# Re-spacing of the sample-attention schedule (key pages, softmax, values, gating, carries) so that halves and pairs overlap across their boundaries

A Trainium2 kernel in raw Bass, reviewed for correctness before it was run.

## The reference

~~~python
import math
import jax
import jax.numpy as jnp
from jax import lax
import numpy as np
D_MODEL = 2048
BATCH = 1
SEQ = 512
DEPTH = 2
DEC_BATCH = 8
DEC_SEQ = 8
PAST_LEN = 2048
PAGE_SIZE = 128
N_MIXERS = 2
NORM_EPS = 1e-6
DA_HEAD_DIM = 128
DA_V_DIM = 2 * DA_HEAD_DIM
DA_HEADS = D_MODEL // DA_V_DIM
DA_QK_WIDTH = DA_HEADS * 2 * DA_HEAD_DIM
DA_WIDTH = DA_HEADS * DA_V_DIM
DA_LAYER_INDEX = 1
LAMBDA_INIT = 0.8 - 0.6 * math.exp(-0.3 * (DA_LAYER_INDEX - 1))
Q_BLOCK = 128
RET_HEADS = 8
RET_K_DIM = D_MODEL // RET_HEADS
RET_V_DIM = 2 * RET_K_DIM
RET_QK_WIDTH = RET_HEADS * RET_K_DIM
RET_WIDTH = RET_HEADS * RET_V_DIM
RET_CHUNK = 128
ROPE_BASE = 10000.0
kernel_name = 'hybrid_diffattn_retention_step'
def rms_norm(x, w):
    xf = x.astype(jnp.float32)
    y = xf * lax.rsqrt(jnp.mean(xf * xf, axis=-1, keepdims=True) + NORM_EPS)
    return (y * w.astype(jnp.float32)).astype(x.dtype)
def head_rms_norm(x):
    return x * lax.rsqrt(jnp.mean(x * x, axis=-1, keepdims=True) + NORM_EPS)
def alibi_slopes():
    return jnp.exp2(-8.0 * jnp.arange(1, DA_HEADS + 1, dtype=jnp.float32) / DA_HEADS)
def retention_log_decay():
    return jnp.log1p(-jnp.exp2(-5.0 - jnp.arange(RET_HEADS, dtype=jnp.float32)))
def rotate(x, pos):
    half = x.shape[-1] // 2
    inv_freq = 1.0 / (ROPE_BASE ** jnp.linspace(0.0, 1.0, half, dtype=jnp.float32))
    ang = pos.astype(jnp.float32)[:, None] * inv_freq[None, :]
    cos = jnp.cos(ang)[None, :, None, :]
    sin = jnp.sin(ang)[None, :, None, :]
    xf = x.astype(jnp.float32)
    x1, x2 = xf[..., :half], xf[..., half:]
    return jnp.concatenate([x1 * cos - x2 * sin, x1 * sin + x2 * cos], axis=-1)
def diff_lambda(lq1, lk1, lq2, lk2):
    f = jnp.float32
    return (jnp.exp(jnp.sum(lq1.astype(f) * lk1.astype(f)))
            - jnp.exp(jnp.sum(lq2.astype(f) * lk2.astype(f))) + LAMBDA_INIT)
def diff_attn_project(h, w_in):
    b, s, _ = h.shape
    proj = h @ w_in
    q = proj[..., :DA_QK_WIDTH].reshape(b, s, DA_HEADS, 2, DA_HEAD_DIM)
    k = proj[..., DA_QK_WIDTH:2 * DA_QK_WIDTH].reshape(b, s, DA_HEADS, 2, DA_HEAD_DIM)
    v = proj[..., 2 * DA_QK_WIDTH:2 * DA_QK_WIDTH + DA_WIDTH].reshape(b, s, DA_HEADS, DA_V_DIM)
    g = proj[..., 2 * DA_QK_WIDTH + DA_WIDTH:]
    return q, k, v, g
def diff_attn_prompt(q, k, v, lam, slopes):
    b, s, nh, _, d = q.shape
    nb = s // Q_BLOCK
    scale = d ** -0.5
    qb = q.reshape(b, nb, Q_BLOCK, nh, 2, d).transpose(1, 0, 2, 3, 4, 5)
    pos_k = jnp.arange(s, dtype=jnp.int32)
    def block(args):
        q_blk, blk = args
        pos_q = blk * Q_BLOCK + jnp.arange(Q_BLOCK, dtype=jnp.int32)
        dist = (pos_q[:, None] - pos_k[None, :]).astype(jnp.float32)
        sc = jnp.einsum('bqhcd,bkhcd->bchqk', q_blk, k).astype(jnp.float32) * scale
        sc = sc - slopes[:, None, None] * dist[None]
        sc = jnp.where(dist >= 0, sc, -jnp.inf)
        p = jax.nn.softmax(sc, axis=-1)
        p = p[:, 0] - lam * p[:, 1]
        return jnp.einsum('bhqk,bkhe->bqhe', p.astype(v.dtype), v)
    o = lax.map(block, (qb, jnp.arange(nb, dtype=jnp.int32)))
    return o.transpose(1, 0, 2, 3, 4).reshape(b, s, nh, -1)
def diff_attn_sample(q, k_new, v_new, cache_k, cache_v, page_table, lam, slopes):
    db, t, nh, _, d = q.shape
    past = page_table.shape[1] * cache_k.shape[1]
    scale = d ** -0.5
    kp = cache_k[page_table].reshape(db, past, nh, 2, d)
    vp = cache_v[page_table].reshape(db, past, nh, -1)
    pos_q = past + jnp.arange(t, dtype=jnp.int32)
    pos_k = jnp.arange(past + t, dtype=jnp.int32)
    dist = (pos_q[:, None] - pos_k[None, :]).astype(jnp.float32)
    s_past = jnp.einsum('bqhcd,bkhcd->bchqk', q, kp)
    s_new = jnp.einsum('bqhcd,bkhcd->bchqk', q, k_new)
    sc = jnp.concatenate([s_past, s_new], axis=-1).astype(jnp.float32) * scale
    sc = sc - slopes[:, None, None] * dist[None]
    sc = jnp.where(dist >= 0, sc, -jnp.inf)
    p = jax.nn.softmax(sc, axis=-1)
    p = (p[:, 0] - lam * p[:, 1]).astype(v_new.dtype)
    return (jnp.einsum('bhqk,bkhe->bqhe', p[..., :past], vp)
            + jnp.einsum('bhqk,bkhe->bqhe', p[..., past:], v_new))
def diff_attn_output(o, g, subln_w, w_out):
    b, s = o.shape[:2]
    of = head_rms_norm(o.astype(jnp.float32)) * subln_w.astype(jnp.float32) * (1.0 - LAMBDA_INIT)
    gated = of.reshape(b, s, DA_WIDTH).astype(g.dtype) * jax.nn.silu(g)
    return gated @ w_out
def ret_project(h, w_in, pos):
    b, s, _ = h.shape
    proj = h @ w_in
    q = rotate(proj[..., :RET_QK_WIDTH].reshape(b, s, RET_HEADS, RET_K_DIM), pos)
    k = rotate(proj[..., RET_QK_WIDTH:2 * RET_QK_WIDTH].reshape(b, s, RET_HEADS, RET_K_DIM), pos) * (RET_K_DIM ** -0.5)
    v = proj[..., 2 * RET_QK_WIDTH:2 * RET_QK_WIDTH + RET_WIDTH].reshape(b, s, RET_HEADS, RET_V_DIM).astype(jnp.float32)
    g = proj[..., 2 * RET_QK_WIDTH + RET_WIDTH:]
    return q.transpose(0, 2, 1, 3), k.transpose(0, 2, 1, 3), v.transpose(0, 2, 1, 3), g
def retention_chunk(s_prev, q, k, v, log_g):
    c = q.shape[2]
    idx = jnp.arange(c, dtype=jnp.float32)
    diff = idx[:, None] - idx[None, :]
    decay = jnp.where(diff >= 0, jnp.exp(log_g[:, None, None] * jnp.maximum(diff, 0.0)), 0.0)
    scores = jnp.einsum('bhid,bhjd->bhij', q, k) * decay
    o = (jnp.einsum('bhij,bhje->bhie', scores, v)
         + jnp.einsum('bhid,bhde->bhie', q, s_prev) * jnp.exp(log_g[:, None] * (idx + 1.0))[:, :, None])
    k_dec = k * jnp.exp(log_g[:, None] * (c - 1.0 - idx))[:, :, None]
    s_new = jnp.exp(log_g * c)[:, None, None] * s_prev + jnp.einsum('bhjd,bhje->bhde', k_dec, v)
    return s_new, o
def retention_prompt(q, k, v, log_g):
    b, nh, s, dk = q.shape
    dv = v.shape[-1]
    nc = s // RET_CHUNK
    def chunks(t):
        return t.reshape(b, nh, nc, RET_CHUNK, t.shape[-1]).transpose(2, 0, 1, 3, 4)
    def step(state, xs):
        qc, kc, vc = xs
        return retention_chunk(state, qc, kc, vc, log_g)
    s0 = jnp.zeros((b, nh, dk, dv), jnp.float32)
    s_fin, oc = lax.scan(step, s0, (chunks(q), chunks(k), chunks(v)))
    o = oc.transpose(1, 2, 0, 3, 4).reshape(b, nh, s, dv)
    return o, s_fin
def ret_output(o, g, w_out):
    b, _, s, _ = o.shape
    on = head_rms_norm(o).transpose(0, 2, 1, 3).reshape(b, s, RET_WIDTH)
    return (on.astype(g.dtype) * jax.nn.silu(g)) @ w_out
def setup_inputs(seed: int = 0) -> dict:
    key = jax.random.key(seed)
    ks = jax.random.split(key, 20)
    f = jnp.float32
    n_pages = PAST_LEN // PAGE_SIZE
    n_used = DEC_BATCH * n_pages
    n_phys = n_used + (n_used + 3) // 4
    in_attn = 2 * DA_QK_WIDTH + 2 * DA_WIDTH
    in_ret = 2 * RET_QK_WIDTH + 2 * RET_WIDTH
    def gain(k, n):
        return 1.0 + 0.05 * jax.random.normal(k, (n,), f)
    page_table = jax.random.permutation(ks[5], n_phys)[:n_used].reshape(DEC_BATCH, n_pages).astype(jnp.int32)
    return {
        'x_prompt': jax.random.normal(ks[0], (BATCH, SEQ, D_MODEL), f),
        'x_sample': jax.random.normal(ks[1], (DEC_BATCH, DEC_SEQ, D_MODEL), f),
        'cache_k': jax.random.normal(ks[2], (n_phys, PAGE_SIZE, DA_HEADS, 2 * DA_HEAD_DIM), f),
        'cache_v': jax.random.normal(ks[3], (n_phys, PAGE_SIZE, DA_HEADS, DA_V_DIM), f),
        'page_table': page_table,
        'state_ret': 0.5 * jax.random.normal(ks[4], (DEC_BATCH, RET_HEADS, RET_K_DIM, RET_V_DIM), f),
        'norm_pre_attn': gain(ks[6], D_MODEL),
        'w_in_attn': jax.random.normal(ks[7], (D_MODEL, in_attn), f) * D_MODEL ** -0.5,
        'lambda_q1': 0.1 * jax.random.normal(ks[8], (DA_HEAD_DIM,), f),
        'lambda_k1': 0.1 * jax.random.normal(ks[9], (DA_HEAD_DIM,), f),
        'lambda_q2': 0.1 * jax.random.normal(ks[10], (DA_HEAD_DIM,), f),
        'lambda_k2': 0.1 * jax.random.normal(ks[11], (DA_HEAD_DIM,), f),
        'subln_w_attn': gain(ks[12], DA_V_DIM),
        'w_out_attn': jax.random.normal(ks[13], (DA_WIDTH, D_MODEL), f) * DA_WIDTH ** -0.5,
        'norm_post_attn': gain(ks[14], D_MODEL),
        'norm_pre_ret': gain(ks[15], D_MODEL),
        'w_in_ret': jax.random.normal(ks[16], (D_MODEL, in_ret), f) * D_MODEL ** -0.5,
        'w_out_ret': jax.random.normal(ks[17], (RET_WIDTH, D_MODEL), f) * RET_WIDTH ** -0.5,
        'norm_post_ret': gain(ks[18], D_MODEL),
    }
def reference(x_prompt, x_sample, cache_k, cache_v, page_table, state_ret,
              norm_pre_attn, w_in_attn, lambda_q1, lambda_k1, lambda_q2, lambda_k2,
              subln_w_attn, w_out_attn, norm_post_attn,
              norm_pre_ret, w_in_ret, w_out_ret, norm_post_ret):
    slopes = alibi_slopes()
    lam = diff_lambda(lambda_q1, lambda_k1, lambda_q2, lambda_k2)
    log_g = retention_log_decay()
    pos_prompt = jnp.arange(SEQ, dtype=jnp.int32)
    pos_sample = PAST_LEN + jnp.arange(DEC_SEQ, dtype=jnp.int32)
    y_prompt, y_sample = x_prompt, x_sample
    for layer in range(DEPTH):
        if layer % N_MIXERS == 0:
            hp = rms_norm(y_prompt, norm_pre_attn)
            hs = rms_norm(y_sample, norm_pre_attn)
            qp, kp, vp, gp = diff_attn_project(hp, w_in_attn)
            qs, ks_, vs, gs = diff_attn_project(hs, w_in_attn)
            op = diff_attn_prompt(qp, kp, vp, lam, slopes)
            osm = diff_attn_sample(qs, ks_, vs, cache_k, cache_v, page_table, lam, slopes)
            y_prompt = y_prompt + rms_norm(diff_attn_output(op, gp, subln_w_attn, w_out_attn), norm_post_attn)
            y_sample = y_sample + rms_norm(diff_attn_output(osm, gs, subln_w_attn, w_out_attn), norm_post_attn)
            k_prompt = kp.reshape(kp.shape[0], kp.shape[1], DA_HEADS, 2 * DA_HEAD_DIM)
            v_prompt = vp
            k_sample = ks_.reshape(ks_.shape[0], ks_.shape[1], DA_HEADS, 2 * DA_HEAD_DIM)
            v_sample = vs
        else:
            hp = rms_norm(y_prompt, norm_pre_ret)
            hs = rms_norm(y_sample, norm_pre_ret)
            qp, kp, vp, gp = ret_project(hp, w_in_ret, pos_prompt)
            qs, ks_, vs, gs = ret_project(hs, w_in_ret, pos_sample)
            op, sp = retention_prompt(qp, kp, vp, log_g)
            ss, osm = retention_chunk(state_ret.astype(jnp.float32), qs, ks_, vs, log_g)
            y_prompt = y_prompt + rms_norm(ret_output(op, gp, w_out_ret), norm_post_ret)
            y_sample = y_sample + rms_norm(ret_output(osm, gs, w_out_ret), norm_post_ret)
            ret_state_prompt = sp.astype(state_ret.dtype)
            ret_state_sample = ss.astype(state_ret.dtype)
    return (y_prompt, y_sample, k_prompt, v_prompt, ret_state_prompt, k_sample, v_sample, ret_state_sample)
_drawn_inputs = setup_inputs
def setup_inputs(seed=0):
    import zlib
    import numpy as np
    out = dict(_drawn_inputs(seed))
    spreads = {}
    factors = {}
    for name, (base, spread) in spreads.items():
        noise = np.random.default_rng([zlib.crc32(name.encode()), seed]).standard_normal(out[name].shape)
        drawn = base * np.exp(spread * noise) if base else spread * noise
        out[name] = jnp.asarray(drawn.astype(out[name].dtype))
    for name, factor in factors.items():
        out[name] = (out[name] * factor).astype(out[name].dtype)
    return out
~~~

## The kernel before

This version passed the check below.

Parts that the change does not touch are left out, as marked.

~~~python
import concourse.bass as bass
from concourse import mybir
from contextlib import ExitStack
import itertools
import math
import numpy as np
D = 2048
SEQ = 512
NB, NQ = 8, 8
SMP = NB * NQ
T = SEQ + SMP
HALF = T // 2
EARLY = 256
PAST, PAGE = 2048, 128
PAGES = PAST // PAGE
HEADS = 8
EPS = 1e-6
LAMBDA_INIT = 0.8 - 0.6 * math.exp(-0.3 * 0)
SCALE = 128 ** -0.5
KT = D // 128
CH = 4
NCH = KT // CH
TILES = [(t, min(128, T - 128 * t)) for t in range(5)]
MASKED = -1e30
HC = 128 + 128 + 64 + 64 + 2 + 1 + 2
KRING, VRING = 4, 8
GROUP = 4
NGROUP = PAGES // GROUP
BATCH = 4
NPICK = 2 * 8 + 2 + 2 * BATCH
HALF_SLOTS = 128
def shape_tables():
# ... lines 33 to 42 left out
    pick = (out_head[:, None] == np.arange(2)[None]).repeat(NQ, 1) * np.tile(out_tok[:, None] == np.arange(NQ)[None], (1, 2))
# ... lines 44 to 54 left out
    where = np.concatenate([np.arange(SEQ), PAST + np.tile(np.arange(NQ), NB)]).astype(f)
# ... lines 56 to 80 left out
def adds(s):
# ... lines 82 to 168 left out
    raise KeyError(k)
def natural_bank(what, j, **_):
    return 7 if what == "r" else 5 - j % 2
class Segment:
    def __init__(self, stages, first=0):
        for s in stages:
            s.a.setdefault("g", first)
        self.stages = stages
class Projections:
# ... lines 178 to 196 left out
    def load(self, n):
        return [Stage("load_w", slot=n % 2, **self.chunks[n])] if n < len(self.chunks) else []
    def tile(self):
        n, i, after, a = self.tiles[self.at]
        self.at += 1
        users = [self.drains[a["cb"], b] for b, _, _ in a["pieces"] if (a["cb"], b) in self.drains]
        self.last = Stage("project", drained=max(users, key=lambda u: u[0])[1] if users else None, **a)
        out = [self.last]
        if i == 2 and n + 1 < len(self.chunks):
            out += [Stage("split_w", slot=(n + 1) % 2)] + self.load(n + 3)
        for cb, kinds in after:
            out.append(Stage("evacuate", cb=cb, pieces=a["pieces"], **kinds))
            for b, _, _ in a["pieces"]:
                self.drains[cb, b] = (self.at, out[-1])
        return out
def project_step(out, proj, inserts):
    for i in range(32):
        out += inserts.get(i, []) + proj.tile()
    assert not any(i > 31 for i in inserts)
def prompt_stages(hp, qb, late=0):
    at = {-2 if qb else 0: "scores", 1: "p_exp", 4: "p_mix", 9: "p_transpose", 13: "pv", 18: "o_norm", 22 + late: "o_transpose", 24 + late: "store_gated"}
    return {i: [Stage(k, hp=hp, qb=qb)] for i, k in at.items()}
def page_slot(k):
    return 2 + k * 7 // 2
class SampleAttention:
    def __init__(self):
        self.pages = [(a, q, bl, p) for a in range(HEADS // 2) for q in range(2) for bl in range(BATCH) for p in range(PAGES)]
        self.values = [(a, q, bl, p) for a in range(HEADS // 2) for q in range(2) for bl in range(BATCH) for p in range(PAGES)]
        self.k_loads, self.v_loads = 0, 0
        self.page_of, self.qk_of, self.value_of, self.mix_of = {}, {}, {}, None
    def load_k(self):
        n = self.k_loads
        if n >= len(self.pages):
            return []
        self.k_loads += 1
        a, q, bl, p = self.pages[n]
        return [Stage("load_k", n=n, pair=a, b=BATCH * q + bl, p=p, freed=self.page_of.get(n - KRING))]
    def load_v(self):
        n = self.v_loads
        if n >= len(self.values):
            return []
        self.v_loads += 1
        a, q, bl, p = self.values[n]
        return [Stage("load_v", n=n, pair=a, b=BATCH * q + bl, p=p, freed=self.value_of.get((n - VRING) // GROUP))]
    def keys(self, h):
        at = {}
        def put(t, *s):
            at.setdefault(t, []).extend(s)
        slot = lambda n: page_slot(n // 2)
        placed = Stage("place_q", pair=h // 2, q=h % 2)
        put(0, placed)
        units = NGROUP * BATCH
        for u in range(units):
            for pp in range(GROUP):
                n = (h * units + u) * GROUP + pp
                page = Stage("page", n=n, u=u, pp=pp, freed=self.qk_of.get(h * units + u - 2))
                self.page_of[n] = page
                if pp == 0 and u:
                    put(slot(u * GROUP + pp), *self.scores(h, u - 1, placed))
                put(slot(u * GROUP + pp), page, *self.load_k())
        put(page_slot(2 * units), *self.scores(h, units - 1, placed))
        put(28, Stage("soft_new", pair=h // 2, q=h % 2))
        put(118, Stage("soft_max", pair=h // 2, q=h % 2))
        put(120, Stage("soft_exp"))
        put(125, Stage("soft_norm"))
        return at
    def scores(self, h, u, placed):
        bl, kg = divmod(u, NGROUP)
        n = (h * NGROUP * BATCH + u) * GROUP
        qk = Stage("qk", u=u, bl=bl, kg=kg, placed=placed, turned=self.page_of[n + GROUP - 1])
        self.qk_of[h * NGROUP * BATCH + u] = qk
        return [qk] + ([Stage("row_scores", bl=bl)] if kg == NGROUP - 1 else [])
    def outputs(self, h):
        at = {}
        def put(t, *s):
            at.setdefault(t, []).extend(s)
        turned = [Stage("e_transpose", n=n) for n in range(NGROUP)]
        for n in range(NGROUP):
            put(7 if n < 2 else 11, turned[n])
        turned.append(Stage("e_new"))
        put(14, turned[-1])
        for m in range(BATCH * NGROUP):
            bl, i = divmod(m, NGROUP)
            t = page_slot(2 * m + 4)
            value = Stage("value", m=h * BATCH * NGROUP + m, bl=bl, i=i, pair=h // 2, turned=turned)
            self.value_of[h * BATCH * NGROUP + m] = value
            put(t, value)
            for c in range(GROUP):
                put(t, *self.load_v())
            if i == NGROUP - 1:
                put(t + 2, Stage("o_copy", after=value, freed=self.mix_of))
                self.mix_of = Stage("mix", b=BATCH * (h % 2) + bl)
                put(t + 5, self.mix_of)
        if h % 2:
            put(127, Stage("sample_sq"))
        return at
def merge(*ds):
    out = {}
    for d in ds:
        for i, s in d.items():
            out.setdefault(i, []).extend(s)
    return out
def sample_slots(att, halves):
    at = {}
    for j, h in enumerate(halves):
        mine = {}
        if h is None:
            continue
        if h == 0:
            mine = merge(mine, {-10: [x for _ in range(KRING) for x in att.load_k()],
                                100: [x for _ in range(VRING) for x in att.load_v()]})
        if h % 2 == 0 and h < HEADS:
            mine = merge(mine, {10: [Stage("load_bias_sample", pair=h // 2)]})
        if 0 < h <= HEADS:
            mine = merge(mine, att.outputs(h - 1))
        if h < HEADS:
            mine = merge(mine, att.keys(h))
        if h >= 3 and h % 2:
            mine = merge(mine, {20: [Stage("sample_gate", pair=(h - 3) // 2)], 22: [Stage("store_sample", pair=(h - 3) // 2)]})
        at = merge(at, {HALF_SLOTS * j + t: x for t, x in mine.items()})
    return at
def prompt_head(head, base, late=0):
    at = {}
    for qb in range(4):
        for t, x in prompt_stages(head % 2, qb, 0 if qb else late).items():
            for y in x:
                y.a["head"] = head
            at = merge(at, {base + 21 * qb + t: x})
    return at
NATURAL_SLOTS = ((1, (93, 100, 107), "k", 0), (3, (130, 137, 144), "k", 1), (4, (163, 163, 172), "v", 0), (6, (226, 226, 235), "v", 1))
STEP_ORDER = ((0, "q"), (0, "k"), (1, "q"), (1, "k"), (0, "v"), (0, "g"), (1, "v"), (1, "g"))
def attention_pair(att, proj, pair):
    at = {}
    for s, t, kind, hh in NATURAL_SLOTS:
        for j, slot in enumerate(t):
            at = merge(at, {slot: [Stage("natural", what=kind, hh=hh, j=j)]}, {slot + 2: [Stage("store_natural", what=kind, hh=hh, j=j)]})
    if pair:
        at = merge(prompt_head(2 * pair - 1, page_slot(0)), at)
    else:
        at = merge(at, {2: [Stage("load_consts")], 90: [Stage("lambda_dot")], 95: [Stage("lambda_exp")], 100: [Stage("row_tables")]})
    at = merge(at, prompt_head(2 * pair, HALF_SLOTS + page_slot(10), 7), sample_slots(att, (2 * pair - 1 if pair else None, 2 * pair)),
               {150: [Stage("load_bias_prompt", head=2 * pair)], 248: [Stage("load_bias_prompt", head=2 * pair + 1)]})
    if pair == HEADS // 2 - 1:
        for part, t in enumerate((232, 240)):
            at = merge(at, {t: [load_gated_attention(part)]}, {t + 10 + k: [split_gated_attention(part, 4 * part + k)] for k in range(4)})
    out = []
    for t in range(2 * HALF_SLOTS):
        if t == HALF_SLOTS:
            out.append(Stage("carry", what="qk"))
        out += at.pop(t, []) + proj.tile()
    for t in sorted(at):
        out += at.pop(t)
    out.append(Stage("carry", what="vg"))
    return out
def load_gated_attention(part, after=None):
    return Stage("load_x", part=part, kt=4 * part, row=4 * part, width=SEQ if part == 3 else T, layer=0, after=after)
def split_gated_attention(part, kt):
    return Stage("split_x", part=part, kt=kt, width=SEQ if part == 3 else T)
def attention_tail(att, proj):
    pairs = HEADS // 2
    at = merge(prompt_head(HEADS - 1, page_slot(0)), sample_slots(att, (2 * pairs - 1, 2 * pairs)))
    at = merge(at, {44: [load_gated_attention(2, proj.last)], 98: [load_gated_attention(3, proj.last)]})
    for k in range(8):
        at = merge(at, {108 + 3 * k: [split_gated_attention(2 + k // 4, 8 + k)]})
    for n in range(128):
        at = merge(at, {n: proj.tile()})
    for n in range(40):
        at = merge(at, {136 + n * 11 // 4: proj.tile()})
    out = []
    for t in range(2 * HALF_SLOTS):
        out += at.pop(t, [])
    assert not at
    for n in range(24):
        out += proj.tile()
    out.append(Stage("sample_gate", pair=pairs - 1))
    out += [Stage("split_s", kt=12 + k, k=k) for k in range(4)]
    out.append(Stage("relay_loads"))
    loads = norm_loads(1)
    for n in range(64):
        out += proj.tile()
# ... lines 377 to 423 left out
def layer_one(proj):
# ... lines 425 to 446 left out
    for t in range(first + 4 * 128 + 64):
        out += at.pop(t, [])
        if t in tiles:
            for x in proj.tile():
# ... lines 451 to 482 left out
def norm_before(proj):
# ... lines 484 to 489 left out
    for t in range(2 * 32):
        out += at[t]() if t in at else []
        out += proj.tile()
    return out
def norm_between(proj):
# ... lines 495 to 501 left out
    for t in range(2 * 32):
        out += at[t]() if t in at else []
        out += proj.tile()
    return out
def norm_last(first):
    at = {first + 16 * s + 19: [Stage("y_sq", s=s, scaled=True)] for s in range(6)}
    squares = [[Stage("y_sq", s=s, lo=lo, hi=hi, scaled=True) for s in (6, 7)] for lo, hi in ((0, EARLY), (EARLY, T))]
# ... lines 509 to 552 left out
        for s, span in order:
            proj.step("in1", columns[s], rows, xs, span=span, after_sums=span is not None, kind="qkvvgg"[s] + "r", hh=s % 2)
    for part in range(4):
        order = [(s, None) for s in range(8)]
        if part == 3:
            order[6:8] = [(6 + n, (n, lo, hi)) for lo, hi in ((0, EARLY), (EARLY, T)) for n in range(2)]
        for s, span in order:
            proj.step("out1", s * 256, [8 * part, 8 * part + 4], xs[8 * (part % 2):8 * (part % 2) + 8], span=span, kind="+" if part else "y",
                      hh=s, layer=1)
    return proj
def plan():
    att = SampleAttention()
    pairs = HEADS // 2
    proj = plan_projections()
    segs = [Segment(norm_before(proj)),
            Segment([Stage("relay_area"), Stage("load_tables")]),
            *[Segment(attention_pair(att, proj, i), first=i) for i in range(pairs)]]
    segs += [Segment(attention_tail(att, proj), first=pairs),
             Segment(norm_between(proj)),
             Segment([Stage("relay_area"), Stage("load_rope")]),
             Segment(layer_one(proj)),
             ]
    stages = [s for seg in segs for s in seg.stages]
    names, total = {}, {}
    for s in stages:
        for name, n in adds(s).items():
            total[name] = total.get(name, 0) + n
            names[name] = n
        s.upto = dict(total)
    return stages, sorted(names)
def hybrid_step_kernel(nc, x_prompt, x_sample, cache_k, cache_v, page_table, state_ret, norm_pre_attn, w_in_attn,
                       lambda_q1, lambda_k1, lambda_q2, lambda_k2, subln_w_attn, w_out_attn, norm_post_attn,
                       norm_pre_ret, w_in_ret, w_out_ret, norm_post_ret,
                       y_prompt, y_sample, k_prompt, v_prompt, ret_state_prompt, k_sample, v_sample, ret_state_sample):
    f32, f32r, i32 = mybir.dt.float32, mybir.dt.float32r, mybir.dt.int32
    ALU, ACT, AX = mybir.AluOpType, mybir.ActivationFunctionType, mybir.AxisListType
    MUL, ADD, SUB, MAX = ALU.mult, ALU.add, ALU.subtract, ALU.max
# ... lines 590 to 593 left out
    gated0_d = nc.dram_tensor("gated_attention", (D, T), f32, kind="Internal").ap()
    gated1_d = nc.dram_tensor("gated_retention", (2 * D, T), f32, kind="Internal").ap()
    x1_d = nc.dram_tensor("x_between_layers", (T, D), f32, kind="Internal").ap()
# ... lines 597 to 601 left out
    LAST_PAGE = ck.shape[0] - 1
# ... lines 603 to 612 left out
    with ctx:
        def sb(name, shape, dt=f32):
            return ctx.enter_context(nc.sbuf_tensor(name, shape, dt))
        XH, XL = sb("XH", [128, KT, T], f32r), sb("XL", [128, KT, T], f32r)
        WR = sb("WR", [128, 2, CH, 256])
        WH, WL = sb("WH", [128, 2, CH, 256], f32r), sb("WL", [128, 2, CH, 256], f32r)
# ... lines 619 to 626 left out
        AREA = 31900
# ... lines 628 to 692 left out
        low, high = [ctx.enter_context(nc.psum_tensor(n, [128, 4, 512], f32)) for n in ("low_banks", "high_banks")]
        bank = [(low, high)[i // 4][:, i % 4, :] for i in range(8)]
        sem = {n: ctx.enter_context(nc.semaphore(n)) for n in sem_names}
        const_in = ctx.enter_context(nc.semaphore("const_in"))
        page_table_clamped = ctx.enter_context(nc.semaphore("page_table_clamped"))
        page_table_in = ctx.enter_context(nc.semaphore("page_table_in"))
        eye_in = ctx.enter_context(nc.semaphore("eye_in"))
        rows_in = ctx.enter_context(nc.semaphore("rows_in"))
        rope_in = ctx.enter_context(nc.semaphore("rope_in"))
        setup_done = ctx.enter_context(nc.semaphore("setup_done"))
        lam_exp = ctx.enter_context(nc.semaphore("lam_exp"))
        lam_dot = ctx.enter_context(nc.semaphore("lam_dot"))
        starts_done = ctx.enter_context(nc.semaphore("starts_done"))
        chain_sem = {e: ctx.enter_context(nc.semaphore(f"{e}_order")) for e in ("dve", "act", "pool")}
        def start_of(name):
            return 16 if name.endswith("_out") or "_out" in name else 1
        DMA_NAMES = {n for n in sem_names if "_in" in n or "_out" in n}
        START = {n: (16 if n in DMA_NAMES else 1) for n in sem_names}
# ... lines 711 to 743 left out
        PE_NAMES = [n for n in sem_names if n.startswith("full") or n in
                    ("w_used", "proj0_full", "y_full", "y_sums", "xt_full", "pv_done", "qk_done")]
        SP_NAMES = [n for n in sem_names if "_in" in n]
        ACT_NAMES = [n for n in sem_names if "_out" in n] + ["w_hi", "exp_ready", "e_rows", "pv_drained", "y_sq", "y_scaled", "x_sq", "x_scaled_act", "x_hi",
                                                            "proj0_drained", "proj1_drained"]
        POOL_NAMES = ["o_rstd", "s_rstd", "y_rstd", "x_rstd", "x_weighed"]
        DVE_NAMES = [n for n in sem_names if n not in PE_NAMES + SP_NAMES + ACT_NAMES + POOL_NAMES]
        block = ctx.enter_context(nc.Block())
        @block.sync
        def _(sp):
# ... lines 754 to 792 left out
            def load_bias_sample(g, pair):
                sp.wait_ge(sem["rows_ready"], c.before("rows_ready"))
                sp.dma_start(pair_row[:], bias_pairs_d[pair]).then_inc(sem["bias_sample_in"], 16)
            def load_tables(g):
                sp.wait_ge(page_table_clamped, 1)
                sp.dma_start(dist_past[:], rows_d[:, 0:PAGES * 32]).then_inc(rows_in, 16)
                sp.dma_start(picks[:], rows_d[:, PAGES * 32:PAGES * 32 + NPICK]).then_inc(rows_in, 16)
            def load_bias_prompt(g, head):
                sp.wait_ge(sem["drained5"], c.before("drained5"))
                sp.dma_start(bH[:], bias_prompt_d[head]
                             ).then_inc(sem["bias_prompt_in"], 16)
# ... lines 804 to 809 left out
            def load_state(g, b):
                sp.wait_ge(sem["state_out"], c.before("state_out"))
                sp.dma_start(Sin[:, b, :].rearrange("p (e v) -> p e v", e=2), st_in[g + b * HEADS]).then_inc(sem["state_in"], 16)
            def load_x_tile(g, t, stage):
                R = TILES[t][1]
# ... lines 815 to 824 left out
        def _(pe):
# ... lines 826 to 832 left out
            def tr(out, a, n=128):
                return nc.tensor.matmul(out, a, ident[0:n, 0:n], start=True, stop=True, is_transpose=True, skip_group_check=True)
            def project(g, slot, k, cb, kt, opens, new_chunk, new_x, after_sums, pieces, start, stop, full, drained):
                if new_chunk:
                    pe.wait_ge(sem["w_lo"], c.before("w_lo"))
# ... lines 838 to 841 left out
                if opens and drained is not None:
                    pe.wait_ge(sem[f"proj{cb}_drained"], c.after(drained, f"proj{cb}_drained"))
                w = slice(cb * 128, cb * 128 + 128)
                for n, (a, x) in enumerate(((WH, XH), (WH, XL), (WL, XH))):
# ... lines 846 to 848 left out
                if full:
                    last.then_inc(sem[full], 1)
            def scores(g, hp, qb, head):
                n = (qb + 1) * 128
                for d in ("proj0_drained", "proj1_drained"):
                    pe.wait_ge(sem[d], c.before(d))
                for cc in range(2):
                    pe.wait_ge(sem[f"drained{4 + cc}"], c.before(f"drained{4 + cc}"))
                    mm(bank[4 + cc][:, 0:n], qT[hp][:, cc, qb * 128:(qb + 1) * 128], kT[hp][:, cc, 0:n]
                       ).then_inc(sem[f"full{4 + cc}"], 1)
            def free(n):
                pe.wait_ge(sem[f"drained{n}"], c.before(f"drained{n}"))
            def p_transpose(g, hp, qb, head):
                pe.wait_ge(sem["p_ready"], c.before("p_ready"))
                free(4)
                for k in range(qb + 1):
                    last = tr(bank[4][:, k * 128:(k + 1) * 128], sc[:, 0, k * 128:(k + 1) * 128])
                last.then_inc(sem["full4"], 1)
            def pv(g, hp, qb, head):
                pe.wait_ge(sem["drained4"], c.before("drained4"))
                free(5)
                for k in range(qb + 1):
                    last = mm(bank[5][:, 0:256], pT[:, k * 128:(k + 1) * 128], vn[hp][:, k, :], start=k == 0, stop=k == qb)
                last.then_inc(sem["full5"], 1)
            def o_transpose(g, hp, qb, head):
                pe.wait_ge(sem["o_normed"], c.before("o_normed"))
                free(4)
                for e in range(2):
                    last = tr(bank[4][:, e * 128:(e + 1) * 128], oP[:, e * 128:(e + 1) * 128])
                last.then_inc(sem["full4"], 1)
            def natural(g, what, hh, j):
                for d in ("proj0_drained", "proj1_drained"):
                    pe.wait_ge(sem[d], c.before(d))
# ... lines 882 to 889 left out
            def place_q(g, pair, q):
# ... lines 891 to 897 left out
                last.then_inc(sem["full4"], 1)
            def qk(g, u, bl, kg, placed, turned):
                pe.wait_ge(sem["k_turned"], c.after(turned, "k_turned"))
                pe.wait_ge(sem["drained4"], c.after(placed, "drained4"))
                pe.wait_ge(sem["s_drained"], c.before("s_drained"))
                for d in range(4):
# ... lines 904 to 911 left out
                    last = mm(bank[5][32 * j:32 * j + 32, 0:SMP], qS[:, j, 32 * q:32 * q + 32], kS[:, j, :])
                last.then_inc(sem["full5"], 1)
            def e_transpose(g, n):
                b = 4 + n % 2
                pe.wait_ge(sem["e_normed"], c.before("e_normed"))
                free(b)
                for p in range(GROUP):
                    last = tr(bank[b][:, p * 128:(p + 1) * 128], sS[:, (n * GROUP + p) * 128:(n * GROUP + p + 1) * 128])
                last.then_inc(sem[f"full{b}"], 1)
            def e_new_(g):
                free(5)
                tr(bank[5][0:SMP, 0:128], sN[:]).then_inc(sem["full5"], 1)
            def value(g, m, bl, i, pair, turned):
                mine = lambda a: a.rearrange("k (m b) -> k m b", b=BATCH)[:, :, bl]
                if i == 0:
                    pe.wait_ge(sem["drained4"], c.after(turned[2], "drained4"))
                    pe.wait_ge(sem["drained5"], c.after(turned[4], "drained5"))
                    pe.wait_ge(sem["pv_drained"], c.before("pv_drained"))
                pe.wait_ge(sem[f"v_in{m % 2}"], START[f"v_in{m % 2}"] + 16 * GROUP * (m // 2 + 1))
                for cc in range(GROUP):
                    rows = e_all[:, bl * NGROUP + i, :].rearrange("k (m a) -> k m a", a=4)[:, :, cc]
                    last = mm(bank[7][32 * cc:32 * cc + 32, :], rows, Vr[:, m % 2 * GROUP + cc, :],
                              start=i == 0, stop=i == NGROUP - 1 and cc > 0)
                if i == NGROUP - 1:
                    last = mm(bank[7][0:32, :], mine(e_new[:]), vS[0:SMP, :], start=False)
                last.then_inc(sem["pv_done"], 1)
            def mix(g, b):
                pe.wait_ge(sem["pv_drained"], c.before("pv_drained"))
                free(5)
                for k in range(4):
                    h = k // 2
                    last = mm(bank[5][:, k * NQ:(k + 1) * NQ], oV[:, k * 128:(k + 1) * 128], picks[:, h * NQ:(h + 1) * NQ])
                last.then_inc(sem["full5"], 1)
            def sample_sq(g):
                pe.wait_ge(sem["sq_ready"], c.done("sq_ready"))
                free(4)
                mm(bank[4][:, 0:256], ones, oQ[:].rearrange("p a b -> p (a b)")).then_inc(sem["full4"], 1)
            def rs_keys(g):
                pe.wait_ge(sem["rotated"], c.before("rotated"))
                free(4)
# ... lines 952 to 1013 left out
            def y_group(g, tiles, after, freed):
# ... lines 1015 to 1019 left out
                for t in tiles:
                    R = TILES[t][1]
# ... lines 1022 to 1069 left out
        def _(act):
# ... lines 1071 to 1092 left out
            def evacuate(g, cb, kind, hh, pieces, layer=None):
# ... lines 1094 to 1099 left out
                if kind == "g":
                    act.wait_ge(sem["drained4"], c.before("drained4"))
                    act.wait_ge(sem["carried"], c.before("carried"))
                    dst, f, extra = sg[:, cb, :], ACT.Silu, sgN[:, hh * 2 + cb, :]
# ... lines 1104 to 1134 left out
                act.wait_ge(sem[f"proj{cb}_drained"], c.done(f"proj{cb}_drained"))
            def p_exp(g, hp, qb, head):
                n = (qb + 1) * 128
                act.wait_ge(sem["max_ready"], c.before("max_ready"))
                for cc in range(2):
# ... lines 1140 to 1143 left out
                    else:
                        o.link(ins)
            def p_transpose(g, hp, qb, head):
                n = (qb + 1) * 128
                act.wait_ge(sem["full4"], c.done("full4"))
                act.wait_ge(sem["full5"], c.before("full5"))
                copy(pT[:, 0:n], bank[4][:, 0:n]).then_inc(sem["drained4"], 1)
            def natural(g, what, hh, j):
                n = natural_bank(what, j)
                act.wait_ge(sem[f"full{n}"], c.done(f"full{n}"))
# ... lines 1154 to 1163 left out
                else:
                    ins = copy(dst[0:SMP, at, cols], bank[n][0:SMP, 0:256])
                ins.then_inc(sem[f"drained{n}"], 1)
            def store_natural(g, what, hh, j):
                n = natural_bank(what, j)
                src = {"k": kn, "v": vn[hh]}[what]
                dp, ds = natural_out[what]
                col = slice(g * 512 + hh * 256, g * 512 + hh * 256 + 256)
                at = 0 if what == "k" else 2 * j
                act.wait_ge(sem[f"drained{n}"], c.before(f"drained{n}"))
                if j < 2:
                    act.dma_start(dp[:, 2 * j:2 * j + 2, col], src[:, at:at + 2, :]).then_inc(sem["natural_out"], 16)
                else:
                    act.dma_start(ds[:, col], src[0:SMP, at, :]).then_inc(sem["natural_out"], 16)
            def store_gated(g, hp, qb, head):
                act.wait_ge(sem["drained4"], c.before("drained4"))
                act.dma_start(gated0_d[head * 256:head * 256 + 256, qb * 128:(qb + 1) * 128].rearrange("(e p) t -> p e t", p=128), gP[:]
                              ).then_inc(sem["gated_out"], 16)
            def soft_exp(g):
                act.wait_ge(sem["rows_ready"], c.before("rows_ready"))
                for n in range(BATCH):
# ... lines 1185 to 1187 left out
            def e_transpose(g, n):
                if n % 2 == 0:
                    act.wait_ge(sem["full4"], c.done("full4"))
                    copy(e_all[:, n * GROUP:(n + 1) * GROUP, :].rearrange("p a b -> p (a b)"), bank[4][:, :]).then_inc(sem["drained4"], 1)
            def o_copy(g, after, freed):
                act.wait_ge(sem["pv_done"], c.after(after, "pv_done"))
                if freed is not None:
                    act.wait_ge(sem["full5"], c.after(freed, "full5"))
                copy(oV[:], bank[7][:, :]).then_inc(sem["pv_drained"], 1)
            def store_sample(g, pair):
                act.wait_ge(sem["gs_ready"], c.before("gs_ready"))
                act.dma_start(gated0_d[pair * 512:pair * 512 + 512, SEQ:T].rearrange("(k p) t -> p k t", p=128), oQ[:]
                              ).then_inc(sem["gs_out"], 16)
            def rs_keys(g):
                act.wait_ge(sem["full5"], c.done("full5"))
                act.wait_ge(sem["padded_in"], c.before("padded_in"))
                copy(kn_s[:], bank[5][0:SMP, 0:256]).then_inc(sem["drained5"], 1)
            def pad_rows(g):
                act.wait_ge(sem["drained5"], c.before("drained5"))
                act.wait_ge(sem["kz_ready"], c.before("kz_ready"))
                for n in ("full4", "full5", "full6", "full7", "drained7"):
# ... lines 1209 to 1213 left out
            def ret_scores(g, c_):
                act.wait_ge(sem["full5"], c.done("full5"))
                copy(kd[:], bank[5][:, 0:256], scale=hc[:, 386:387]).then_inc(sem["drained5"], 1)
            def square(c_):
                o.link(copy(oN[:, c_, :], bank[6][:, :]))
# ... lines 1219 to 1229 left out
            def store_state_p(g):
                act.wait_ge(sem["drained4"], c.before("drained4"))
                act.wait_ge(sem["drained5"], c.before("drained5"))
                act.dma_start(sp_out[g], Sp[:]).then_inc(sem["sp_out"], 16)
            def store_state(g, b):
                for n in range(4, 8):
                    act.wait_ge(sem[f"drained{n}"], c.before(f"drained{n}"))
                act.dma_start(st_out[g + b * HEADS], Sin[:, b, :].rearrange("p (e v) -> p e v", e=2)).then_inc(sem["state_out"], 16)
            def store_ret(g, t):
                n, R = 6 + t % 2, TILES[t][1]
                act.wait_ge(sem[f"drained{n}"], c.before(f"drained{n}"))
                act.dma_start(gated1_d[g * 512:g * 512 + 512, t * 128:t * 128 + R].rearrange("(k p) t -> p k t", p=128),
                              gt[:, t % 2, :].rearrange("p (k t) -> p k t", k=4)[:, :, 0:R]).then_inc(sem[f"gt_out{t % 2}"], 16)
# ... lines 1243 to 1250 left out
            def x_sq(g, t, stage, after):
                R = TILES[t][1]
# ... lines 1253 to 1259 left out
            def x_scale(g, t, by, after, weighed, freed):
                if by == "act":
                    R = TILES[t][1]
# ... lines 1263 to 1271 left out
            def store_x(g, t, stage, after):
                R = TILES[t][1]
# ... lines 1274 to 1286 left out
        def _(dve):
# ... lines 1288 to 1324 left out
            def evacuate(g, cb, kind, hh, pieces, layer=None):
                if kind == "+":
# ... lines 1327 to 1335 left out
                    dve.wait_ge(sem[f"proj{cb}_drained"], c.done(f"proj{cb}_drained"))
            def scores(g, hp, qb, head):
                n = (qb + 1) * 128
                dve.wait_ge(sem["bias_prompt_in"], c.before("bias_prompt_in"))
                for cc in range(2):
                    dve.wait_ge(sem[f"full{4 + cc}"], c.done(f"full{4 + cc}"))
                    v.scalar_tensor_tensor(out=sc[:, cc, 0:n], in0=bank[4 + cc][:, 0:n], scalar=SCALE,
                                           in1=bH[:, 384 - qb * 128:512], op0=MUL, op1=ADD).then_inc(sem[f"drained{4 + cc}"], 1)
                for cc in range(2):
                    dve.wait_ge(sem[f"drained{4 + cc}"], c.done(f"drained{4 + cc}"))
                    ins = v.reduce_max(pst[:, cc:cc + 1], sc[:, cc, 0:n], AX.X, negate=True)
                    if cc:
                        ins.then_inc(sem["max_ready"], 1)
                    else:
                        o.link(ins)
            def p_mix(g, hp, qb, head):
                n = (qb + 1) * 128
                dve.wait_ge(sem["exp_ready"], c.before("exp_ready"))
# ... lines 1354 to 1356 left out
                v.scalar_tensor_tensor(out=sc[:, 0, 0:n], in0=sc[:, 1, 0:n], scalar=pst[:, 5:6], in1=sc[:, 0, 0:n],
                                       op0=MUL, op1=ADD).then_inc(sem["p_ready"], 1)
            def pv(g, hp, qb, head):
                dve.wait_ge(sem["p_ready"], c.before("p_ready"))
                dve.wait_ge(sem["full5"], c.done("full5"))
                v.tensor_copy(oP[:], bank[5][:, 0:256]).then_inc(sem["drained5"], 1)
                dve.wait_ge(sem["drained5"], c.done("drained5"))
                o.link(v.tensor_tensor_reduce(out=sc[:, 1, 0:256], in0=oP[:], in1=oP[:], scale=1.0, scalar=0.0, op0=MUL, op1=ADD,
                                              accum_out=pst[:, 6:7]))
                variance(pst[:, 6:7], 256).then_inc(sem["o_var"], 1)
            def o_norm(g, hp, qb, head):
                dve.wait_ge(sem["o_rstd"], c.before("o_rstd"))
                v.tensor_scalar(oP[:], oP[:], pst[:, 7:8], None, MUL).then_inc(sem["o_normed"], 1)
            def o_transpose(g, hp, qb, head):
                dve.wait_ge(sem["full4"], c.done("full4"))
                dve.wait_ge(sem["proj0_drained"], c.before("proj0_drained"))
                dve.wait_ge(sem["proj1_drained"], c.before("proj1_drained"))
                dve.wait_ge(sem["gated_out"], c.before("gated_out"))
                for e in range(2):
                    ins = v.scalar_tensor_tensor(out=gP[:, e, :], in0=bank[4][:, e * 128:(e + 1) * 128], scalar=subln[:, e:e + 1],
                                                 in1=sg[:, e, qb * 128:(qb + 1) * 128], op0=MUL, op1=MUL)
                    if e:
                        ins.then_inc(sem["drained4"], 1)
                    else:
                        o.link(ins)
            def place_q(g, pair, q):
                dve.wait_ge(sem["qk_done"], c.before("qk_done"))
                dve.wait_ge(sem["full4"], c.done("full4"))
                for a in range(4):
# ... lines 1386 to 1389 left out
                    else:
                        ins.then_inc(sem["drained4"], 1)
            def load_tables(g):
                dve.wait_ge(page_table_in, 16)
                v.tensor_scalar(pt[:], pt[:], 0, LAST_PAGE, MAX, ALU.min).then_inc(page_table_clamped, 1)
            def page(g, n, u, pp, freed):
# ... lines 1396 to 1399 left out
                v.transpose(KTs[u % 2][:, :, 32 * pp:32 * pp + 32], Kr[:, slot, :].rearrange("p (m i) -> p m i", i=32)
                            ).then_inc(sem["k_turned"], 1)
            def row_scores(g, bl):
                cols = slice(bl * 512, (bl + 1) * 512)
                for n in ("qk_done", "full4", "full5", "bias_sample_in"):
# ... lines 1405 to 1417 left out
            def soft_new(g, pair, q):
                dve.wait_ge(sem["full5"], c.done("full5"))
                dve.wait_ge(sem["bias_sample_in"], c.before("bias_sample_in"))
                at = 1 + q * SMP
                v.tensor_tensor(sN[:], bank[5][:, 0:SMP], pair_row[:, at:at + SMP], ADD).then_inc(sem["drained5"], 1)
                dve.wait_ge(sem["drained5"], c.done("drained5"))
                o.link(v.reduce_max(gmax[:, 4:5], sN[:], AX.X))
            by_token = stat_T[:].rearrange("p (q a) -> p q a", a=4)
# ... lines 1426 to 1428 left out
            def own_row(to):
                return v.tensor_tensor_reduce(out=row_junk[:], in0=own, in1=row_all[:, 0:BATCH], scale=1.0, scalar=0.0, op0=MUL, op1=ADD,
                                              accum_out=to)
            def soft_max(g, pair, q):
                o.link(v.scalar_tensor_tensor(out=stat[:, 0:BATCH], in0=own_bias, scalar=gmax[:, 4:5], in1=gmax[:, 0:BATCH], op0=ADD, op1=MAX))
                o.link(v.transpose(stat_T[:], stat[:]))
# ... lines 1435 to 1633 left out
            def x_sq(g, t, stage, after):
                R = TILES[t][1]
                dve.wait_ge(sem["x_sq"], c.done("x_sq"))
                variance(xss[0:R, t, 0:1], D).then_inc(sem["x_var"], 1)
            def x_scale(g, t, by, after, weighed, freed):
                if by == "dve":
                    R = TILES[t][1]
# ... lines 1641 to 1661 left out
        def _(pool):
# ... lines 1663 to 1697 left out
            def x_sq(g, t, stage, after):
                R = TILES[t][1]
                pool.wait_ge(sem["x_var"], c.done("x_var"))
                rsqrt(xss[0:R, t, 1:2], xss[0:R, t, 0:1], "x_rstd", R)
            def x_weigh(g, t, after, freed):
                R = TILES[t][1]
# ... lines 1704 to 1712 left out
_INS = ["x_prompt", "x_sample", "cache_k", "cache_v", "page_table", "state_ret", "norm_pre_attn", "w_in_attn",
        "lambda_q1", "lambda_k1", "lambda_q2", "lambda_k2", "subln_w_attn", "w_out_attn", "norm_post_attn",
        "norm_pre_ret", "w_in_ret", "w_out_ret", "norm_post_ret"]
_OUTS = [(1, SEQ, D), (NB, NQ, D), (1, SEQ, HEADS, 256), (1, SEQ, HEADS, 256), (1, HEADS, 256, 512),
         (NB, NQ, HEADS, 256), (NB, NQ, HEADS, 256), (NB, HEADS, 256, 512)]
def kernel(**inputs):
# ... lines 1719 to 1724 left out
    for name in _INS:
        a = _np.ascontiguousarray(inputs[name])
        arrays[f"in_{name}"] = a
        args.append(nc.dram_tensor(f"in_{name}", a.shape, _mybir.dt.from_np(a.dtype), kind="ExternalInput").ap())
    for i, shape in enumerate(_OUTS):
        args.append(nc.dram_tensor(f"out_{i}", shape, _mybir.dt.float32, kind="ExternalOutput").ap())
# ... lines 1731 to 1734 left out
~~~

## The change

The change spreads the sample attention's work more evenly under the projection matmuls. Key pages go every four slots and value groups every eight, and what does not fit in a 128-slot half runs on into the next half or pair. `attention_pairs` therefore builds one slot table for all pairs and hands the remainder to `attention_tail` as `begun`. Softmax, transposes, the `vg` carry, sample gating and its store move later to match, and `value` waits only for the transposed block it reads, and for `e_new` only where it uses it.

~~~diff
--- before.py
+++ after.py
@@ -215,10 +215,12 @@
     assert not any(i > 31 for i in inserts)
 def prompt_stages(hp, qb, late=0):
     at = {-2 if qb else 0: "scores", 1: "p_exp", 4: "p_mix", 9: "p_transpose", 13: "pv", 18: "o_norm", 22 + late: "o_transpose", 24 + late: "store_gated"}
     return {i: [Stage(k, hp=hp, qb=qb)] for i, k in at.items()}
+VALUES_FROM = 22
+PROMPT_FROM = 2, 37
 def page_slot(k):
-    return 2 + k * 7 // 2
+    return 2 + 4 * k
 class SampleAttention:
     def __init__(self):
         self.pages = [(a, q, bl, p) for a in range(HEADS // 2) for q in range(2) for bl in range(BATCH) for p in range(PAGES)]
         self.values = [(a, q, bl, p) for a in range(HEADS // 2) for q in range(2) for bl in range(BATCH) for p in range(PAGES)]
@@ -243,9 +245,9 @@
         def put(t, *s):
             at.setdefault(t, []).extend(s)
         slot = lambda n: page_slot(n // 2)
         placed = Stage("place_q", pair=h // 2, q=h % 2)
-        put(0, placed)
+        put(4, placed)
         units = NGROUP * BATCH
         for u in range(units):
             for pp in range(GROUP):
                 n = (h * units + u) * GROUP + pp
@@ -255,11 +257,11 @@
                     put(slot(u * GROUP + pp), *self.scores(h, u - 1, placed))
                 put(slot(u * GROUP + pp), page, *self.load_k())
         put(page_slot(2 * units), *self.scores(h, units - 1, placed))
         put(28, Stage("soft_new", pair=h // 2, q=h % 2))
-        put(118, Stage("soft_max", pair=h // 2, q=h % 2))
-        put(120, Stage("soft_exp"))
-        put(125, Stage("soft_norm"))
+        put(HALF_SLOTS + 4, Stage("soft_max", pair=h // 2, q=h % 2))
+        put(HALF_SLOTS + 6, Stage("soft_exp"))
+        put(HALF_SLOTS + 11, Stage("soft_norm"))
         return at
     def scores(self, h, u, placed):
         bl, kg = divmod(u, NGROUP)
         n = (h * NGROUP * BATCH + u) * GROUP
@@ -271,14 +273,15 @@
         def put(t, *s):
             at.setdefault(t, []).extend(s)
         turned = [Stage("e_transpose", n=n) for n in range(NGROUP)]
         for n in range(NGROUP):
-            put(7 if n < 2 else 11, turned[n])
+            put(17 + 2 * n, turned[n])
         turned.append(Stage("e_new"))
-        put(14, turned[-1])
+        put(25, turned[-1])
+        gap = 8 if h < HEADS - 1 else 6
         for m in range(BATCH * NGROUP):
             bl, i = divmod(m, NGROUP)
-            t = page_slot(2 * m + 4)
+            t = VALUES_FROM + gap * m
             value = Stage("value", m=h * BATCH * NGROUP + m, bl=bl, i=i, pair=h // 2, turned=turned)
             self.value_of[h * BATCH * NGROUP + m] = value
             put(t, value)
             for c in range(GROUP):
@@ -287,9 +290,9 @@
                 put(t + 2, Stage("o_copy", after=value, freed=self.mix_of))
                 self.mix_of = Stage("mix", b=BATCH * (h % 2) + bl)
                 put(t + 5, self.mix_of)
         if h % 2:
-            put(127, Stage("sample_sq"))
+            put(VALUES_FROM + gap * 15 + 6, Stage("sample_sq"))
         return at
 def merge(*ds):
     out = {}
     for d in ds:
@@ -311,9 +314,9 @@
             mine = merge(mine, att.outputs(h - 1))
         if h < HEADS:
             mine = merge(mine, att.keys(h))
         if h >= 3 and h % 2:
-            mine = merge(mine, {20: [Stage("sample_gate", pair=(h - 3) // 2)], 22: [Stage("store_sample", pair=(h - 3) // 2)]})
+            mine = merge(mine, {48: [Stage("sample_gate", pair=(h - 3) // 2)], 50: [Stage("store_sample", pair=(h - 3) // 2)]})
         at = merge(at, {HALF_SLOTS * j + t: x for t, x in mine.items()})
     return at
 def prompt_head(head, base, late=0):
     at = {}
@@ -324,38 +327,44 @@
             at = merge(at, {base + 21 * qb + t: x})
     return at
 NATURAL_SLOTS = ((1, (93, 100, 107), "k", 0), (3, (130, 137, 144), "k", 1), (4, (163, 163, 172), "v", 0), (6, (226, 226, 235), "v", 1))
 STEP_ORDER = ((0, "q"), (0, "k"), (1, "q"), (1, "k"), (0, "v"), (0, "g"), (1, "v"), (1, "g"))
-def attention_pair(att, proj, pair):
+def attention_pair(att, pair):
     at = {}
     for s, t, kind, hh in NATURAL_SLOTS:
         for j, slot in enumerate(t):
             at = merge(at, {slot: [Stage("natural", what=kind, hh=hh, j=j)]}, {slot + 2: [Stage("store_natural", what=kind, hh=hh, j=j)]})
     if pair:
-        at = merge(prompt_head(2 * pair - 1, page_slot(0)), at)
+        at = merge(prompt_head(2 * pair - 1, PROMPT_FROM[0]), at)
     else:
         at = merge(at, {2: [Stage("load_consts")], 90: [Stage("lambda_dot")], 95: [Stage("lambda_exp")], 100: [Stage("row_tables")]})
-    at = merge(at, prompt_head(2 * pair, HALF_SLOTS + page_slot(10), 7), sample_slots(att, (2 * pair - 1 if pair else None, 2 * pair)),
-               {150: [Stage("load_bias_prompt", head=2 * pair)], 248: [Stage("load_bias_prompt", head=2 * pair + 1)]})
+    at = merge({HALF_SLOTS: [Stage("carry", what="qk")]}, at, prompt_head(2 * pair, HALF_SLOTS + PROMPT_FROM[1], 7),
+               sample_slots(att, (2 * pair - 1 if pair else None, 2 * pair)),
+               {150: [Stage("load_bias_prompt", head=2 * pair)], 248: [Stage("load_bias_prompt", head=2 * pair + 1)]},
+               {2 * HALF_SLOTS + 16: [Stage("carry", what="vg")]})
     if pair == HEADS // 2 - 1:
         for part, t in enumerate((232, 240)):
             at = merge(at, {t: [load_gated_attention(part)]}, {t + 10 + k: [split_gated_attention(part, 4 * part + k)] for k in range(4)})
-    out = []
-    for t in range(2 * HALF_SLOTS):
-        if t == HALF_SLOTS:
-            out.append(Stage("carry", what="qk"))
-        out += at.pop(t, []) + proj.tile()
-    for t in sorted(at):
-        out += at.pop(t)
-    out.append(Stage("carry", what="vg"))
-    return out
+    for x in at.values():
+        for y in x:
+            y.a.setdefault("g", pair)
+    return at
+def attention_pairs(att, proj):
+    at, segments = {}, []
+    for pair in range(HEADS // 2):
+        at = merge(at, {2 * HALF_SLOTS * pair + t: x for t, x in attention_pair(att, pair).items()})
+        out = []
+        for t in range(2 * HALF_SLOTS * pair, 2 * HALF_SLOTS * (pair + 1)):
+            out += at.pop(t, []) + proj.tile()
+        segments.append(Segment(out, first=pair))
+    return segments, {t - HEADS * HALF_SLOTS: x for t, x in at.items()}
 def load_gated_attention(part, after=None):
     return Stage("load_x", part=part, kt=4 * part, row=4 * part, width=SEQ if part == 3 else T, layer=0, after=after)
 def split_gated_attention(part, kt):
     return Stage("split_x", part=part, kt=kt, width=SEQ if part == 3 else T)
-def attention_tail(att, proj):
+def attention_tail(att, proj, begun):
     pairs = HEADS // 2
-    at = merge(prompt_head(HEADS - 1, page_slot(0)), sample_slots(att, (2 * pairs - 1, 2 * pairs)))
+    at = merge(begun, prompt_head(HEADS - 1, PROMPT_FROM[0]), sample_slots(att, (2 * pairs - 1, 2 * pairs)))
     at = merge(at, {44: [load_gated_attention(2, proj.last)], 98: [load_gated_attention(3, proj.last)]})
     for k in range(8):
         at = merge(at, {108 + 3 * k: [split_gated_attention(2 + k // 4, 8 + k)]})
     for n in range(128):
@@ -564,11 +573,11 @@
     att = SampleAttention()
     pairs = HEADS // 2
     proj = plan_projections()
     segs = [Segment(norm_before(proj)),
-            Segment([Stage("relay_area"), Stage("load_tables")]),
-            *[Segment(attention_pair(att, proj, i), first=i) for i in range(pairs)]]
-    segs += [Segment(attention_tail(att, proj), first=pairs),
+            Segment([Stage("relay_area"), Stage("load_tables")])]
+    attention, begun = attention_pairs(att, proj)
+    segs += [*attention, Segment(attention_tail(att, proj, begun), first=pairs),
              Segment(norm_between(proj)),
              Segment([Stage("relay_area"), Stage("load_rope")]),
              Segment(layer_one(proj)),
              ]
@@ -923,17 +932,18 @@
                 tr(bank[5][0:SMP, 0:128], sN[:]).then_inc(sem["full5"], 1)
             def value(g, m, bl, i, pair, turned):
                 mine = lambda a: a.rearrange("k (m b) -> k m b", b=BATCH)[:, :, bl]
                 if i == 0:
-                    pe.wait_ge(sem["drained4"], c.after(turned[2], "drained4"))
-                    pe.wait_ge(sem["drained5"], c.after(turned[4], "drained5"))
+                    mine_turned = "drained%d" % (4 + bl % 2)
+                    pe.wait_ge(sem[mine_turned], c.after(turned[bl], mine_turned))
                     pe.wait_ge(sem["pv_drained"], c.before("pv_drained"))
                 pe.wait_ge(sem[f"v_in{m % 2}"], START[f"v_in{m % 2}"] + 16 * GROUP * (m // 2 + 1))
                 for cc in range(GROUP):
                     rows = e_all[:, bl * NGROUP + i, :].rearrange("k (m a) -> k m a", a=4)[:, :, cc]
                     last = mm(bank[7][32 * cc:32 * cc + 32, :], rows, Vr[:, m % 2 * GROUP + cc, :],
                               start=i == 0, stop=i == NGROUP - 1 and cc > 0)
                 if i == NGROUP - 1:
+                    pe.wait_ge(sem["drained5"], c.after(turned[4], "drained5"))
                     last = mm(bank[7][0:32, :], mine(e_new[:]), vS[0:SMP, :], start=False)
                 last.then_inc(sem["pv_done"], 1)
             def mix(g, b):
                 pe.wait_ge(sem["pv_drained"], c.before("pv_drained"))
~~~

## The check

The check is the build for the chip, then a run in the instruction-level simulator with its race detector on. The run must end, and the outputs must be finite and agree with the reference within bounds. The ways it can end:

A. it passes
B. a data race: two accesses to the same memory (SBUF, PSUM or DRAM) that nothing orders, a PSUM bank conflict among them
C. a semaphore race: a wait that different increments can meet, or an increment or clear that is not ordered with a wait and can change what the wait sees
D. deadlock or hang: instructions wait on each other for ever, whether the build finds the cycle, the simulator stops, or the run times out
E. NaN or inf turns up in an output or on the way
F. wrong values: finite, but they differ from the reference by more than the check allows
G. a read of memory that was never written or still holds another tile's data, or an access out of bounds
H. the build refuses the kernel: no space, an operand or instruction that the hardware rules do not allow, or a check of the builder such as low-precision accumulation
I. the chip stops the program with an error

## The review, before the run

The stage list fixes the order on every engine, and `c.before` counts only stages earlier in that list. So each moved producer must still precede its consumers.

**Found safe**
- Key ring: the last `qk` and `row_scores` of a half sit at `page_slot(32)` = 130, slot 2 of the next half. The next `place_q` is at slot 4, and its DVE side waits `qk_done`. Unit 1 of the next half, which reuses that `KTs` slot, starts at slot 10.
- `pair_row`: the spilled `row_scores` is at 2 and `soft_max` at 4. `load_bias_sample` is at 10 and waits `rows_ready`.
- `sS`: `e_transpose` reads it at 17, 19, 21 and 23. The next `row_scores` is at 34 and waits `full4` and `full5`.
- `sN`: `e_new` reads it at 25. `soft_new` rewrites it at 28 after a later `full5`.
- `e_all`: the last value of the old half is at 22+120 = 142, slot 14. The first overwrite follows the transpose at 17, ordered by PE order and `full4`.
- New `value` waits: batch `bl` reads `e_all` blocks 4·bl to 4·bl+3, which is `turned[bl]` in bank 4+bl%2. `e_new` is read only at `i == 3`, after the added wait.
- Bank 7: `o_copy` at t+2 precedes the next batch's first value at t+8 (t+6 with the short gap). `mix` at t+5 precedes `sample_sq`.
- `carry vg` at 272 follows the last `vS` reader at 270 and precedes the first new one, slot 46 of the next pair. Its own wait is not shown. It formerly followed `mix` and now precedes it.
- Slot tables: `begun` is shifted by 1024. The last half uses gap 6 and ends at slot 118, so `assert not at` holds.

**Least trusted: the DRAM round trip of the gated samples in the tail**

`sample_gate` and `store_sample` moved from slots 20 and 22 to 48 and 50. In the tail, half `h = 7` is at j = 0, so pair (7−3)//2 = 2 is stored at slot 50. The store writes `gated0_d[1024:1536, SEQ:T]` through ACT's `act.dma_start(gated0_d[pair * 512:pair * 512 + 512, SEQ:T]...)`.

The consumer did not move: `{44: [load_gated_attention(2, proj.last)], ...}`. Part 2 has `row=4*part` = 8, that is rows 1024 to 1535. Its `width=SEQ if part == 3 else T` is T, so it includes the sample columns. Before the change the order was store 22, load 44. Now it is load 44, store 50.

`load_x` is not shown. If it waits `c.before("gs_out")` as the kernel does elsewhere, at slot 44 that counts only pairs 0 and 1. `proj.last` is a projection from the previous segment and says nothing about the store.

Nothing visible orders the opposite direction either. The load's data is first consumed by `split_x` from slot 108, and the store waits only for `gs_ready`. The SP read and the ACT write of the same DRAM bytes are therefore unordered.

The read would most likely find never-written `gated0_d`, hence NaN in the output projection's input. The race should be reported when the store runs, before the split at 108 consumes those values. Parts 0 and 1 are safe: they load at 232 and 240 of pair 3, and pair 1 was stored at slot 50 of that pair. Part 3 excludes the samples, which come through `split_s`.

A hidden wait in `load_x` on an absolute `gs_out` count could still rescue this.

A 0.10, B 0.65, C 0.02, D 0.03, E 0.10, F 0.03, G 0.06, H 0.01, I 0.00

Forecast: B

## The result

The version produced NaN or inf.

~~~text
NonfiniteError: gated_attention has 32768 nan elements, 11.11111111111111%
~~~

## The repair

A later version passed the same check. Against the failing version:

~~~diff
--- before.py
+++ after.py
@@ -358,19 +358,19 @@
         segments.append(Segment(out, first=pair))
     return segments, {t - HEADS * HALF_SLOTS: x for t, x in at.items()}
 def load_gated_attention(part, after=None):
     return Stage("load_x", part=part, kt=4 * part, row=4 * part, width=SEQ if part == 3 else T, layer=0, after=after)
 def split_gated_attention(part, kt):
     return Stage("split_x", part=part, kt=kt, width=SEQ if part == 3 else T)
 def attention_tail(att, proj, begun):
     pairs = HEADS // 2
     at = merge(begun, prompt_head(HEADS - 1, PROMPT_FROM[0]), sample_slots(att, (2 * pairs - 1, 2 * pairs)))
-    at = merge(at, {44: [load_gated_attention(2, proj.last)], 98: [load_gated_attention(3, proj.last)]})
+    at = merge(at, {54: [load_gated_attention(2, proj.last)], 98: [load_gated_attention(3, proj.last)]})
     for k in range(8):
         at = merge(at, {108 + 3 * k: [split_gated_attention(2 + k // 4, 8 + k)]})
     for n in range(128):
         at = merge(at, {n: proj.tile()})
     for n in range(40):
         at = merge(at, {136 + n * 11 // 4: proj.tile()})
     out = []
     for t in range(2 * HALF_SLOTS):
         out += at.pop(t, [])
~~~

## Why

**Where the order went wrong.** The change moved the sample gate and its store to later slots:

`{48: [Stage("sample_gate", pair=(h - 3) // 2)], 50: [Stage("store_sample", pair=(h - 3) // 2)]}`

They had stood at 20 and 22. `attention_tail` calls `sample_slots(att, (2 * pairs - 1, 2 * pairs))`. With `pairs` = 4, its first half is h = 7 at j = 0, so pair (7−3)//2 = 2 is stored at tail slot 50.

That store writes `gated0_d[pair * 512:pair * 512 + 512, SEQ:T]`, which is rows 1024 to 1535, columns 512 to 575.

The load of those rows stayed at slot 44: `{44: [load_gated_attention(2, proj.last)], ...}`. Part 2 has `row=4 * part` = 8 blocks of 128, so it starts at row 1024. Its width is T, because only part 3 uses `SEQ`. The old order was store at 22, load at 44. The new order is load at 44, store at 50.

**How the message comes about.** The SP engine's load reads the DRAM tensor named `gated_attention` before ACT's store has filled the sample columns. The simulator fills unwritten memory with NaN.

The numbers fit one such load. Four blocks of 128 rows by T = 576 columns is 512 · 576 = 294912 elements. The sample columns are 512 · 64 = 32768, which is 1/9, or 11.11 %. Over the whole tensor (2048 · 576) the share would be 2.8 %. The prompt columns of those rows, heads 4 and 5, were already there.

The count alone would also fit part 0 or part 1. The order excludes them. Those parts load at slots 232 and 240 of the last pair, after pair 0 was stored in the third pair's segment and pair 1 at slot 50 of the last pair's. Part 3 does not read the sample columns.

**The repair.** One line changes: 44 becomes 54. Slot 54 follows slot 50, so the store again precedes the load in the stage list, as in the version that passed. No other line changes. The new page spacing, value spacing, carries and `value` waits all stay, so none of them caused this failure by itself.

The repair cures the fault. A later slot by itself orders nothing between ACT and SP. The repaired version passed with the race detector on, so a wait presumably takes its count from the stage order and now includes this store.

**Not settled.** The body of `load_x` is left out, so its engine and its exact wait are inferences. Whether a race would also have been reported, had the NaN check not stopped the run, is not known either.

## On a chip

Yes. On a chip the load, if it again ran ahead of the store, would take whatever bytes `gated0_d` held in those 32768 places and feed them to the output projection, so `y_sample` and `ret_state_sample` would most likely be wrong, probably without an error. This rests on the stage order in the code and on the Trainium skill's "DMA: Bandwidth & Descriptors" page, which says a DMA that reads what another writes must wait for that DMA's completion semaphore; no chip run is shown.

## The review in hindsight

The review found the cause exactly: tail slots 44 and 50, the rows from 1024, the full width T and the NaN from never-written memory. It forecast B where the result is E.

The step that went wrong is "The race should be reported when the store runs, before the split at 108 consumes those values." It assumed without checking that NaN is noticed only when an engine consumes the loaded data. The message names `gated_attention`, the load's DRAM source, and its percentage is a share of one load. The check therefore fires when the DMA reads.

The review's own order pointed that way. A race report needs both accesses, and the load stands six slots ahead of the store. The read of NaN comes first unless the load is held back. The slots show this before any run, although they do not state where the simulator checks for NaN.

## What to carry to other kernels

When a producer moves later in a schedule whose waits count the stages placed before them, look up every consumer whose slot is a fixed number elsewhere, including those that go through a DRAM buffer. Such a wait can be met without the late producer, because that producer is not in its count. If the consumer comes first and reads, as float, DRAM bytes that were never written, expect a NaN report at the read before a race report at the later write. A NaN count divided by its percentage gives the number of elements that were checked, which can identify the load.
